# A change to a kernel

A Trainium2 kernel in raw Bass. Each change is traced through the code before it is run; then its result is given, and at the end why.

## The inputs

From the reference program:

~~~python
D_MODEL = 1024
BATCH = 1
SEQ = 256
DEPTH = 2
PLE_DIM = 256
CHUNK = 128
EPS = 1e-6
N_BRANCH = 2
M_HEADS = 4
M_QK = 128
M_V = 256
M_INNER = M_HEADS * M_V
S_INNER = 2 * D_MODEL
S_HEADDIM = 64
S_HEADS = S_INNER // S_HEADDIM
S_GROUPS = 4
S_STATE = 128
S_CONV = 4
S_CONV_DIM = S_INNER + 2 * S_GROUPS * S_STATE
D_FF = 2816
SPLIT_SIZES = (M_HEADS * M_QK, M_HEADS * M_QK, M_INNER, M_INNER, M_HEADS, M_HEADS,
               S_INNER, S_CONV_DIM, S_HEADS, N_BRANCH * D_MODEL)
D_IN = 2 * M_HEADS * M_QK + 2 * M_INNER + 2 * M_HEADS + S_INNER + S_CONV_DIM + S_HEADS + N_BRANCH * D_MODEL
kernel_name = "hybrid_mlstm_ssd_macaron_trunk"
~~~

The reference program's inputs, by name, type and shape:

~~~text
x: float32 [1, 256, 1024]
p: float32 [2, 1, 256, 256]
g_ffn1: float32 [2, 1024]
w1_ffn1: float32 [2, 1024, 2816]
w3_ffn1: float32 [2, 1024, 2816]
w2_ffn1: float32 [2, 2816, 1024]
g_mix: float32 [2, 1024]
w_in: float32 [2, 1024, 10280]
b_igate: float32 [2, 4]
b_fgate: float32 [2, 4]
g_mlstm_head: float32 [2, 4, 256]
conv_w: float32 [2, 4, 3072]
conv_b: float32 [2, 3072]
dt_bias: float32 [2, 32]
a_log: float32 [2, 32]
d_skip: float32 [2, 32]
g_ssm_out: float32 [2, 2048]
w_branch_a: float32 [2, 1024, 1024]
w_branch_b: float32 [2, 2048, 1024]
w_out: float32 [2, 1024, 1024]
g_ffn2: float32 [2, 1024]
w1_ffn2: float32 [2, 1024, 2816]
w3_ffn2: float32 [2, 1024, 2816]
w2_ffn2: float32 [2, 2816, 1024]
g_ple: float32 [2, 1024]
w_ple_gate: float32 [2, 1024, 1024]
w_ple: float32 [2, 256, 1024]
g_final: float32 [1024]
~~~

## The kernel

This version passes the check below. Parts that the changes do not touch are left out, as marked.

~~~python
from contextlib import ExitStack
import concourse.bass as bass
from concourse import mybir
F32 = mybir.dt.float32
F32R = mybir.dt.float32r
BF16 = mybir.dt.bfloat16
ALU = mybir.AluOpType
ACT = mybir.ActivationFunctionType
AX_X = mybir.AxisListType.X
P = 128
EPS = 1e-6
RING = 3
def trunk(nc, T, out):
    DEPTH, D, FF = T["w1_ffn1"].shape
    S = T["x"].shape[1]
    CH = 128
    NC = S // CH
    D_IN = T["w_in"].shape[2]
    MH = T["b_igate"].shape[1]
    MV = T["g_mlstm_head"].shape[2]
    MQK = 128
    SH = T["dt_bias"].shape[1]
    SI = T["g_ssm_out"].shape[1]
    HP = SI // SH
    SCONV, CDIM = T["conv_w"].shape[1:]
    NG = 4
    EH = SH // NG
    PLE = T["p"].shape[3]
    KD = D // P
# ... lines 30 to 44 left out
    GU = 9
    BC, QK, X01, X23, V, Z0, Z1, O, GA = range(GU)
# ... lines 47 to 61 left out
    with ctx:
        top = [nc.sbuf_base + 64 if isinstance(nc.sbuf_base, int) else 1024]
        top[0] = (top[0] + 63) // 64 * 64
        def at(name, shape, dt, off):
            n = 1
            for d in shape[1:]:
                n *= d
            n *= 2 if dt == BF16 else 4
            return nc.alloc_sbuf_tensor_at(name, shape, dt, offset=off), off + (n + 31) // 32 * 32
        def sb(name, shape, dt=F32):
            t, top[0] = at(name, shape, dt, top[0])
            return t
        def place(off, n, period=256):
            return off + (n - off) % period
        top[0] = place(top[0], 320, 1024)
        raw = [sb(f"w_raw{i}", [P, KD, NP]) for i in range(RING)]
        whi = [sb(f"w_hi{i}", [P, KD, NP], F32R) for i in range(RING)]
# ... lines 79 to 86 stand in the diff
        feat_at = top[0]
# ... lines 88 to 95 stand in the diff
        u_lo = sb("u_lo", [P, KD, S], F32R)
# ... lines 97 to 102 stand in the diff
        p_proj = y_feat[:, 8:16, :].rearrange("p a b -> p (a b)").rearrange("p (c d) -> p c d", c=NC)
        p_tok = gate_a[:, 0:2, :]
# ... lines 105 to 111 stand in the diff
        ones = sb("ones", [P, P])
# ... lines 113 to 117 left out
        wsm = sb("wsm", [P, KD, 40])
# ... lines 119 to 125 stand in the diff
        M4 = sb("M4", [P, MH, S])
        squares, _ = at("squares", [P, 2, D // 2], F32, squares_at)
# ... lines 128 to 147 left out
        seg, a = at("seg", [P, NC, EH, P], F32, a)
        xcv_at = a
        xcv, a = at("xcv", [P, 4, S], F32, a)
        bcv, a = at("bcv", [P, 2, S], F32, a)
        cs, a = at("cs", [P, EH, P], F32, a)
# ... lines 153 to 155 left out
        scT, a = at("scT", [P, NC, P], F32, a)
# ... lines 157 to 163 stand in the diff
        num, a = at("num", [P, NC, 258], F32, a)
        osg, a = at("osg", [P, 2, S], F32, a)
        late_end = a
# ... lines 167 to 176 stand in the diff
        inter = cst
        cbm, a = at("cbm", [P, NC, P], F32, a)
# ... lines 179 to 218 left out
        bank = [ctx.enter_context(nc.psum_tensor(f"bank{i}", [P, 512], F32)) for i in range(8)]
        def two(b):
            return bank[b][:, :].rearrange("p (m s) -> p m s", m=2)
        def half(q):
            return slice(q * (D // 2), (q + 1) * (D // 2))
        def chunk(c):
            return slice(c * P, (c + 1) * P)
        def four(x):
# ... lines 227 to 237 stand in the diff
            ha32_ready ha_hi_ready ha_ready group_ready group_free ysq_ready yb_hi_ready yb_ready yss_done
            yvar_ready yrms_ready merge_read mrg_ready m_hi_ready m_lo_ready ple_tanh pt_done pt_ready pp_done
            pp_ready g_fin_loaded row_bcast dve_chain pool_chain""".split()
        sem = {n: ctx.enter_context(nc.semaphore(n)) for n in names}
# ... lines 242 to 246 left out
            def add(self, ins):
                ins.then_inc(self.s, 1)
                self.n += 1
# ... lines 250 to 258 left out
        def _(sp):
# ... lines 260 to 270 left out
            def wide(k, w, lay, rows0, c0):
# ... lines 272 to 274 left out
                dst = four(raw[slot])
                sp.dma_start(dst[:, 0:2], src[:, 0:2]).then_inc(w_raw[slot], 16)
                sp.dma_start(dst[:, 2:4], src[:, 2:4]).then_inc(w_raw[slot], 16)
            def pair(k, slot, w1, w3, lay, rows0, c0):
                sp.wait_ge(sem["w_lo"], lay * NU + k + 1)
                dst = four(raw[slot])
# ... lines 281 to 339 left out
                    sp.wait_ge(sem["y_out_ready"], 2 * c + q + 1)
# ... lines 341 to 343 left out
        def _(pool):
            g_ = nc.gpsimd
# ... lines 346 to 373 left out
            def taps(g):
# ... lines 375 to 379 left out
                g_.tensor_copy(gcb[:, 2:6], par[:, bass.ds(g * 4 + 96, 4)]).then_inc(sem["taps_ready"], 1)
            def group(lay, g, first, last):
# ... lines 382 to 386 left out
                g_.tensor_copy(ghn[:, :], par[:, bass.ds(g * 2 + 136, 2)]).then_inc(sem["group_ready"], 1)
                def token_columns():
                    pool.wait_ge(sem["tok_ready"], lay * 2 + 2)
                    g_.tensor_copy(gtk[:, :].unsqueeze(2), tokc[:, :, bass.ds(g, 1)]).then_inc(sem["gtk_ready"], 1)
                token_columns()
# ... lines 392 to 407 stand in the diff
                    taps(g + 1)
                pool.wait_ge(sem["ysq_ready"], G + 1)
                g_.tensor_tensor(ysum[:, :, :], ysum[:, :, :], zs[:, :, :], ALU.add).then_inc(sem["ysum_ready"], 1)
            for lay in range(DEPTH):
# ... lines 412 to 417 stand in the diff
                group(lay, NG - 1, False, True)
# ... lines 419 to 426 left out
        def _(act):
# ... lines 428 to 455 left out
            def features(lay, n, c, order, tiles=range(KD)):
                N = lay * 4 + n
                for k in tiles:
                    if k % 4 == 0:
                        act.wait_ge(sem["uT_done"], N * 4 + 2 * c + k // 4 + 1)
                    a_.activation(U_HI[n][:, k, chunk(c)], bank[order[2 * c + k // 4]][:, chunk(k % 4)], ACT.Copy,
                                  scale=par[:, 144 + 8 * n + k:145 + 8 * n + k]).then_inc(sem["u_hi_ready"], 1)
# ... lines 463 to 477 left out
                    a_.activation(wsm_hi[:, :, :], wsm[:, :, :], ACT.Copy).then_inc(sem["wsm_hi_ready"], 1)
                mean_square(lay, n, 1)
            def row_scale(lay, n):
                act.wait_ge(sem["rB_done"], lay + 1)
                a_.activation(rB[:, :], bank[6][:, S:2 * S], ACT.Copy).then_inc(sem["rB_ready"], 1)
            def ffn(lay, f, k0):
                F = lay * 2 + f
                def silu(done_sem, done_value, c, b):
                    act.wait_ge(sem[done_sem], done_value)
                    a_.activation(sa[:, c, :], bank[6 - 2 * b + c][:, 0:NP], ACT.Silu,
                                  scale=rms[:, c:c + 1]).then_inc(sem["silu_done"], 1)
# ... lines 489 to 509 left out
                        act.wait_ge(sem["h1T_done"], F + 1)
# ... lines 511 to 527 left out
                block((FT - 3) // 2, 1, last=True)
                norm(lay, 2 * f + 1, (4, 5, 6, 7), lambda: shi(lay, k0 + U_FFN + 1))
# ... lines 530 to 543 stand in the diff
                    def scaled(u):
                        act.wait_ge(sem["evac"], lay * NE + g * GE + (SCALED.index(u) + RING + 1))
                    def values():
                        p = (FIRST if first else LATER).index(V)
                        act.wait_ge(sem["unit_done"], lay * NU + g * GU + (K_MIX + p + RING + 1))
                        for c in range(NC):
                            i = a_.activation(vtok[:, c, 0:MV], bank[p % RING][:, c * MV:(c + 1) * MV], ACT.Copy,
                                              scale=rms[:, c:c + 1])
                        i.then_inc(sem["v_ready"], 1)
# ... lines 553 to 571 stand in the diff
                    def transposed_copies():
                        act.wait_ge(sem["gtk_ready"], G + 1)
                        act.wait_ge(sem["cbm_done"], G + 1)
                        a_.activation(ktok[:, :], bank[5][:, 384:512], ACT.Copy, scale=gtk[:, 5:6])
                        a_.activation(btok[:, :], bank[5][:, 256:384], ACT.Copy).then_inc(sem["btok_ready"], 1)
                    if first:
# ... lines 578 to 581 left out
                        i.then_inc(sem["rdiag_ready"], 1)
# ... lines 583 to 585 left out
                        a_.activation(e_a[:, :], row_all[:, lay, 40:72], ACT.Exp).then_inc(sem["ea_ready"], 1)
                        act.wait_ge(sem["x_abs"], lay + 1)
# ... lines 588 to 615 stand in the diff
                        tanh_conv(2, xcv[:, 2:4, :])
                    else:
# ... lines 618 to 622 left out
                        decay(1)
# ... lines 624 to 630 stand in the diff
                        step(5)
                    scaled(Z0)
                    a_.activation(zth[:, :, :], zs[:, 0:2, :], ACT.Tanh, scale=0.5).then_inc(sem["z_tanh"], 1)
# ... lines 634 to 636 left out
                    a_.activation(cst[:, 0:257], bank[3][:, 0:257], ACT.Copy).then_inc(sem["cst_ready"], 1)
                    a_.activation(num[:, 0, 0:257], bank[4][:, 0:257], ACT.Copy).then_inc(sem["num0_ready"], 1)
                    def second_gate():
                        scaled(Z1)
                        act.wait_ge(sem["zth_ready"], G * 2 + 1)
                        a_.activation(zth[:, :, :], zs[:, 2:4, :], ACT.Tanh, scale=0.5).then_inc(sem["z_tanh"], 1)
# ... lines 643 to 647 left out
                        act.wait_ge(sem["yi_done"], G + 1)
                        a_.activation(st[:, :], bank[4][:, :], ACT.Copy).then_inc(sem["st_ready"], 1)
                    def head_squares():
                        act.wait_ge(sem["num1_ready"], G + 1)
# ... lines 652 to 668 left out
                    scaled(O)
# ... lines 670 to 683 stand in the diff
                    a_.activation(zs[:, :, :], y_feat[:, bass.ds(g * 4, 4), :], ACT.Square).then_inc(sem["ysq_ready"], 1)
                    if not first:
                        scaled(GA)
                        a_.activation(gate_a[:, bass.ds(g * 2, 2), :], gate_a[:, bass.ds(g * 2, 2), :], ACT.Tanh,
                                      scale=0.5).then_inc(sem["gate_tanh"], 1)
# ... lines 689 to 693 left out
                a_.activation(gate_a[:, 0:2, :], gate_a[:, 0:2, :], ACT.Tanh, scale=0.5).then_inc(sem["gate_tanh"], 1)
# ... lines 695 to 698 left out
                    act.wait_ge(sem["par_ready"], lay + 1)
# ... lines 700 to 714 left out
                act.wait_ge(sem["ysum_ready"], lay * NG + NG + 1)
# ... lines 716 to 721 left out
                    act.wait_ge(sem["evac"], lay * NE + (NG * GE + q + RING + 1))
                    a_.activation(gate_b[:, 2 * q:2 * q + 2, :], gate_b[:, 2 * q:2 * q + 2, :], ACT.Tanh, scale=0.5)\
                        .then_inc(sem["gate_tanh"], 1)
                act.wait_ge(sem["yB_done"], lay + 1)
                a_.activation(rB[:, :], bank[7][:, 0:S], ACT.Copy).then_inc(sem["yB_ready"], 1)
# ... lines 727 to 759 left out
                    act.wait_ge(sem["par_ready"], lay + 2)
# ... lines 761 to 771 left out
        def _(dve):
# ... lines 773 to 776 left out
            dve.sem_inc(sem["evac"], RING)
            dve.sem_inc(sem["group_free"], 1)
            dve.sem_inc(sem["merge_read"], 2)
            dve.sem_inc(sem["ysum_ready"], 1)
# ... lines 781 to 829 left out
                            dve.wait_ge(sem["res_done"], stage * 3 + 2 * c + q + 1)
# ... lines 831 to 849 left out
                    dve.wait_ge(sem["up0_done"], done_value)
# ... lines 851 to 893 left out
            def softplus_gates(lay):
                dve.wait_ge(sem["pre_ready"], lay + 1)
# ... lines 896 to 927 left out
                dve.wait_ge(sem["ea_ready"], lay + 1)
                v_.scalar_tensor_tensor(out=dA[:, :, :], in0=spx[:, :, 4:36], scalar=-1.0,
# ... lines 930 to 939 stand in the diff
                    s = slice(c * P, (c + 1) * P)
                    ch.add(v_.tensor_tensor_scan(r_b[:, s], ones[0:MH, :], bank[6][0:MH, S + c * P:S + (c + 1) * P], 0.0,
                                                 ALU.mult, ALU.subtract))
# ... lines 943 to 958 left out
                    .then_inc(sem["row_ready"], 1)
            def groups(lay):
                v_.memset(xin[:, :, :, 0:3], 0.0)
                ch.add(v_.memset(vtok[:, :, MV:MV + 1], 1.0))
                def body(g, first):
# ... lines 964 to 970 left out
                    def evac(u, dst):
                        unit_done(u)
                        v_.tensor_tensor(dst, two(place_of(u) % RING), by_token(rB[:, :]), ALU.mult).then_inc(sem["evac"], 1)
                    def taken(u):
                        dve.wait_ge(sem["evac"], lay * NE + g * GE + (SCALED.index(u) + RING + 1))
# ... lines 976 to 1011 left out
                            .then_inc(sem["cbm_done"], 1)
# ... lines 1013 to 1021 left out
                        v_.tensor_tensor(kT[:, :], bank[b][:, S:2 * S], rB[:, :], ALU.mult).then_inc(sem["evac"], 1)
                    def gate_half(i):
                        dve.wait_ge(sem["z_tanh"], G * 2 + (i + 1))
                        v_.scalar_tensor_tensor(out=zs[:, 2 * i:2 * i + 2, :], in0=zth[:, :, :], scalar=1.0,
                                                in1=zs[:, 2 * i:2 * i + 2, :], op0=ALU.add, op1=ALU.mult)\
                            .then_inc(sem["zth_ready"], 1)
# ... lines 1028 to 1033 left out
                        dve.wait_ge(sem["cum_exp"], lay + 1)
# ... lines 1035 to 1039 left out
                            .then_inc(sem["num1_ready"], 1)
                        dve.wait_ge(sem["num1_ready"], G + 1)
# ... lines 1042 to 1055 left out
                    def heads_scaled():
# ... lines 1057 to 1060 left out
                            i = v_.tensor_scalar(num[:, c, 0:MV], num[:, c, 0:MV], hsc[:, c:c + 1], None, ALU.mult)
# ... lines 1062 to 1072 stand in the diff
                        step(0)
                        dve.wait_ge(sem["rB_ready"], lay + 1)
                        dve.wait_ge(sem["small_done"], lay + 1)
                        v_.tensor_tensor(pre_row[:, :], bank[7][0:40, 0:S], rB[0:40, :], ALU.mult)\
                            .then_inc(sem["pre_row_ready"], 1)
# ... lines 1078 to 1080 left out
                        dve.wait_ge(sem["taps_ready"], G + 1)
# ... lines 1082 to 1087 stand in the diff
                        evac(X01, xin[:, 1, :, 3:])
                        silu(0, bcv[:, :, :])
# ... lines 1090 to 1100 left out
                        dve.wait_ge(sem["ysum_ready"], G + 1)
# ... lines 1102 to 1112 left out
                    else:
# ... lines 1114 to 1134 left out
                        dve.wait_ge(sem["ysum_ready"], G + 1)
# ... lines 1136 to 1141 stand in the diff
                        step(7)
                    if not first:
# ... lines 1144 to 1151 left out
                    dve.wait_ge(sem["y_done"], G + 1)
# ... lines 1153 to 1158 left out
                    dve.wait_ge(sem["zth_ready"], G * 2 + 2)
# ... lines 1160 to 1162 left out
                                            op0=ALU.mult, op1=ALU.mult).then_inc(sem["y_ready"], 1)
                    dve.wait_ge(sem["o_tanh"], G + 1)
# ... lines 1165 to 1168 left out
                    v_.tensor_tensor(osg[:, :, :], osg[:, :, :], two(3), ALU.mult).then_inc(sem["ha32_ready"], 1)
                    dve.wait_ge(sem["ha_hi_ready"], G + 1)
                    v_.tensor_tensor(ha_lo[:, bass.ds(g * 2, 2), :], osg[:, :, :],
                                     ha_hi[:, bass.ds(g * 2, 2), :].bitcast(F32), ALU.subtract).then_inc(sem["ha_ready"], 1)
# ... lines 1173 to 1179 left out
                body(0, True)
# ... lines 1181 to 1188 stand in the diff
            v_.tensor_copy(par[:, 144:176], bank[2][:, 0:32]).then_inc(sem["par_ready"], 1)
            ch.add(v_.tensor_copy(par_all[:, 1, 144:176], bank[2][:, 32:64]))
            for lay in range(DEPTH):
                if lay == 0:
                    dve.wait_ge(sem["par_ready"], lay + 1)
                    dve.wait_ge(sem["w_hi_first"], 1)
                    v_.tensor_tensor(four(wlo[0])[:, 0:2, :], four(raw[0])[:, 0:2, :], four(whi[0])[:, 0:2, :].bitcast(F32),
                                     ALU.subtract).then_inc(sem["w_lo_first"], 1)
                    low(lay, 0, 0, (4, 5, 0, 1), tiles=range(0, 4))
                    dve.wait_ge(sem["w_hi"], 1)
                    v_.tensor_tensor(four(wlo[0])[:, 2:4, :], four(raw[0])[:, 2:4, :], four(whi[0])[:, 2:4, :].bitcast(F32),
                                     ALU.subtract).then_inc(sem["w_lo"], 1)
# ... lines 1201 to 1219 left out
                dve.wait_ge(sem["wsm_hi_ready"], lay + 1)
                v_.tensor_tensor(wsm_lo[:, :, :], wsm[:, :, :], wsm_hi[:, :, :].bitcast(F32),
                                 ALU.subtract).then_inc(sem["wsm_ready"], 1)
                variance(lay, 1)
                groups(lay)
                dve.wait_ge(sem["ysum_ready"], lay * NG + NG + 1)
# ... lines 1226 to 1228 left out
                        .then_inc(sem["evac"], 1)
# ... lines 1230 to 1247 left out
                    dve.wait_ge(sem["gate_tanh"], (lay + 1) * 2 * NG)
# ... lines 1249 to 1257 left out
                    dve.wait_ge(sem["yB_ready"], lay + 1)
# ... lines 1259 to 1284 left out
                    v_.tensor_copy(par[:, 144:176], par_all[:, lay + 1, 144:176]).then_inc(sem["par_ready"], 1)
                    dve.wait_ge(sem["par_ready"], lay + 2)
# ... lines 1287 to 1301 left out
                                            in1=g_fin[:, half(q)], op0=ALU.mult, op1=ALU.mult).then_inc(sem["y_out_ready"], 1)
        @block.tensor
        def _(pe):
            mm = nc.tensor.matmul
# ... lines 1306 to 1310 left out
            def feat(slot, b, xh, xl, seeded=False, between=None, ready=None, place=KD // 2):
                for m in range(2):
                    o = bank[b][:, m * S:(m + 1) * S]
                    cs = slice(m * P, (m + 1) * P)
                    for k in range(KD):
                        if between and m == 1 and k == place:
                            between()
                        if ready is not None and m == 0:
                            pe.wait_ge(sem["u_lo_ready"], ready + k + 1)
                        for q, (w, x) in enumerate(((whi, xh), (whi, xl), (wlo, xh))):
                            i = mm(o, w[slot][:, k, cs], x[:, k, :], start=(k + q == 0 and not seeded),
                                   stop=(k == KD - 1 and q == 2 and not seeded), skip_group_check=seeded)
                i.then_inc(sem["unit_done"], 1)
            def tok(slot, b, xh, xl, between=None, ready=None):
                for c in range(NC):
                    if c and between and ready is None:
                        between()
                    o = bank[b][:, c * NP:(c + 1) * NP]
                    cs = slice(c * P, (c + 1) * P)
                    for k in range(KD):
                        if ready is not None:
                            if c == 0 and k == KD // 2:
                                between()
                            pe.wait_ge(sem["u_lo_ready"], ready + c * KD + k + 1)
                        mm(o, xh[:, k, cs], whi[slot][:, k, :], start=(k == 0), stop=False)
                        mm(o, xh[:, k, cs], wlo[slot][:, k, :], start=False, stop=False)
                        i = mm(o, xl[:, k, cs], whi[slot][:, k, :], start=False, stop=(k == KD - 1))
                i.then_inc(sem["unit_done"], 1)
# ... lines 1339 to 1342 left out
                ins.then_inc(sem["uT_done"], 1)
# ... lines 1344 to 1364 left out
                pe.wait_ge(sem["rdiag_ready"], lay + 1)
                for c in range(NC):
                    ins = mm(bank[6][:, S + c * P:S + (c + 1) * P], ones[:, :], rdiag[:, c, :], start=True, stop=True)
                ins.then_inc(sem["rB_done"], 1)
            def ffn(lay, f, k0):
# ... lines 1370 to 1375 left out
                def up(slot, b, rows0, start, gate_done=None):
                    for m in range(4):
                        o = bank[b + m // 2][:, (m % 2) * S:(m % 2 + 1) * S]
                        cs = slice(m * P, (m + 1) * P)
# ... lines 1380 to 1399 left out
                    i.then_inc(sem["h1T_done"], 1)
# ... lines 1401 to 1414 left out
                    pe.wait_ge(sem["par_ready"], 1)
# ... lines 1416 to 1422 left out
                         rest=lambda: weights(lay, k0 + 1)).then_inc(sem["up0_done"], 1)
                else:
                    weights(lay, k0 + 1)
                    wide(s[1], 6, 0, x2, 4, False, True, ready=N * 16).then_inc(sem["up0_done"], 1)
# ... lines 1427 to 1438 left out
                    up(s[0], nb, 4, False, gate_done=sem["up0_done"])
# ... lines 1440 to 1461 left out
                    down(s[2], 0, 0, q, True).then_inc(sem["res_done"], 1)
# ... lines 1463 to 1465 left out
                down(s[2], 0, 1, 0, True).then_inc(sem["res_done"], 1)
                down(s[2], 0, 1, 1, True).then_inc(sem["unit_done"], 1)
            def small(lay):
                pe.wait_ge(sem["wsm_ready"], lay + 1)
# ... lines 1470 to 1473 left out
            def small_back(lay):
                pe.wait_ge(sem["pre_row_ready"], lay + 1)
                for c in range(NC):
                    i = mm(bank[7][:, c * 40:(c + 1) * 40], pre_row[:, c * P:(c + 1) * P], ident[0:40, 0:40],
                           start=True, stop=True)
# ... lines 1479 to 1489 stand in the diff
                    i = mm(bank[6][:, r * MH:(r + 1) * MH], r_x[:, r, :], ident[0:MH, 0:MH], start=True, stop=True)
                i.then_inc(sem["row_back"], 1)
            def groups(lay):
                def body(g, first):
                    G = pe.snap(lay * NG + g)
                    order = FIRST if first else LATER
                    def evac(u, of=g):
                        if u == V:
                            pe.wait_ge(sem["v_ready"], lay * NG + of + 1)
                        else:
                            pe.wait_ge(sem["evac"], lay * NE + of * GE + (SCALED.index(u) + RING + 1))
                    def unit(u, kind):
                        p = order.index(u)
                        weights(lay, g * GU + (K_MIX + p))
                        if p >= RING:
                            evac(order[p - RING])
# ... lines 1506 to 1525 stand in the diff
                        nc.tensor.transpose(bank[5][:, 256:384], bcv[:, 0, 0:P], ident[:, :])
                        nc.tensor.transpose(bank[5][:, 384:512], kT[:, 0:P], ident[:, :]).then_inc(sem["cb_done"], 1)
# ... lines 1528 to 1534 left out
                    def chunk_heads():
# ... lines 1536 to 1538 left out
                        mm(bank[3][:, 0:257], ktok[:, :], vtok[:, 0, 0:257], start=True, stop=True)
                        mm(bank[4][:, 0:257], scT[:, 0, :], vtok[:, 0, 0:257], start=True, stop=True)
                        mm(bank[5][:, 0:257], scT[:, 1, :], vtok[:, 1, 0:257], start=True, stop=True)\
# ... lines 1542 to 1548 stand in the diff
                                                        ident[:, :])
                        i.then_inc(sem["xtr_done"], 1)
# ... lines 1551 to 1554 left out
                    def state():
                        pe.wait_ge(sem["xw_ready"], G + 1)
                        pe.wait_ge(sem["num0_ready"], G + 1)
                        mm(bank[4][:, :], btok[:, :], xwe[:, :], start=True, stop=True).then_inc(sem["yi_done"], 1)
                    def outputs(c):
                        pe.wait_ge(sem["m_ready"], G * 2 + 2)
                        if c == 1:
                            pe.wait_ge(sem["st_ready"], G + 1)
                            pe.wait_ge(sem["cs_ready"], G + 1)
# ... lines 1564 to 1578 left out
                    if first:
# ... lines 1580 to 1582 left out
                        unit(V, lambda *a: tok(*a, between=chunk1, ready=(lay * 4 + 1) * 16))
                        small(lay)
                        norm_rows(lay, 1)
# ... lines 1586 to 1601 stand in the diff
                        unit(O, feat)
# ... lines 1603 to 1607 left out
                        unit(GA, lambda *a: feat(*a, between=state_and_outputs))
                        outputs(1).then_inc(sem["y_done"], 1)
# ... lines 1610 to 1623 stand in the diff
                        inputs_transposed()
                        unit(Z1, feat)
# ... lines 1626 to 1629 left out
                        outputs(1).then_inc(sem["y_done"], 1)
# ... lines 1631 to 1646 left out
                    pe.wait_ge(sem["evac"], lay * NE + (NG * GE + (q + 1 if q != 2 else RING + 1)))
                    feat((K_GB + q) % RING, GATE_BANK[q], u_hi, u_lo)
                    if q == 1:
                        pe.wait_ge(sem["ysum_ready"], lay * NG + NG + 1)
# ... lines 1651 to 1653 left out
                pe.wait_ge(sem["ydiag_ready"], lay + 1)
                for c in range(NC):
                    i = mm(bank[7][:, c * P:(c + 1) * P], ones[:, :], rdiag[:, c, :], start=True, stop=True)
                i.then_inc(sem["yB_done"], 1)
                with nc.tensor.Fori(0, 4) as m:
                    pe.wait_ge(sem["ha_ready"], lay * NG + NG)
                    pe.wait_ge(sem["evac"], lay * NE + (NG * GE + RING + 3))
# ... lines 1661 to 1705 left out
                    out_unit(3, 0, q, stop=True).then_inc(sem["res_done"], 1)
# ... lines 1707 to 1712 left out
                out_unit(3, 1, 0, stop=True).then_inc(sem["res_done"], 1)
# ... lines 1714 to 1723 left out
                wide(s[1], 0, 0, x2, 4, False, True, ready=N * 16).then_inc(sem["gate_done"], 1)
# ... lines 1725 to 1729 left out
                wide(s[3], 1, 0, x2, 4, False, True, rest=lambda: weights(lay, K_PLE + 3)).then_inc(sem["gate_done"], 1)
# ... lines 1731 to 1754 left out
~~~

## The check

Each version is built for the chip and then run in the instruction-level simulator with its race detector on. The run must end, and the outputs must be finite and agree with the reference within bounds. A version can fail by a data race, a semaphore race, a deadlock, NaN or inf, wrong values, a read of memory that it has not written, or a refusal by the build. The simulator fills memory that was never written with NaN and refuses most reads of bytes that still belong to an earlier tile.

## Change 1, to the kernel above

~~~diff
--- before.py
+++ after.py
@@ -79,8 +79,8 @@
         wlo = [sb(f"w_lo{i}", [P, KD, NP], F32R) for i in range(RING)]
         h = sb("h", [P, NC, D])
         gate_a = sb("gate_a", [P, KD, S])
-        tri_gt_r = sb("tri_gt_r", [P, P], F32R)
-        dA_hi = sb("dA_hi", [P, NC, SH], F32R)
+        tri_le_r = sb("tri_le_r", [P, P], F32R)
+        acol = sb("acol", [P, NC, SH])
         e_a = sb("e_a", [P, SH])
         dcol = sb("dcol", [P, SI // P])
         top[0] = place(top[0], 256, 1024)
@@ -88,8 +88,12 @@
         f_hi = sb("f_hi", [P, KD, S], F32R)
         f_lo = sb("f_lo", [P, KD, S], F32R)
         top[0] = place(feat_at, 512, 1024)
+        ha_hi_at = top[0]
         ha_hi = sb("ha_hi", [P, 2 * MH, S], F32R)
+        ha_lo_at = top[0]
         ha_lo = sb("ha_lo", [P, 2 * MH, S], F32R)
+        last_group = 2 * (MH - 1) * S * 4
+        pick = [at(f"pick{b}", [P, EH // 2, P], F32R, off + last_group)[0] for b, off in enumerate((ha_hi_at, ha_lo_at))]
         top[0] = place(top[0], 512, 1024)
         token_at = top[0] + 320
         u_hi = sb("u_hi", [P, KD, S], F32R)
@@ -97,6 +101,7 @@
         top[0] = token_at
         m_hi = sb("m_hi", [P, KD, S], F32R)
         m_lo = sb("m_lo", [P, KD, S], F32R)
+        acs_at = top[0] + (NG - 1) * (SI // P // NG) * S * 4
         y_feat = sb("y_feat", [P, SI // P, S])
         U_HI, U_LO = (f_hi, u_hi, f_hi, m_hi), (f_lo, u_lo, f_lo, m_lo)
         w_ple = y_feat[:, 0:8, :].rearrange("p a b -> p (a b)").rearrange("p (k m) -> p k m", k=2)
@@ -105,7 +110,7 @@
         p_feat = gate_a[:, 2:4, :]
         g_fin = gate_a[:, 0:4, :].rearrange("p a b -> p (a b)")
         top[0] = place(top[0], 64)
-        ones_r = sb("ones_r", [P, P], F32R)
+        acs, _ = at("acs", [P, NG, S], F32R, acs_at)
         ident = sb("ident", [P, P])
         tri_le = sb("tri_le", [P, P])
         tri_gt = sb("tri_gt", [P, P])
@@ -119,7 +124,6 @@
         pre = sb("pre", [P, NC, 40])
         spx = sb("spx", [P, NC, 36])
         dA = sb("dA", [P, NC, SH])
-        dA_lo = sb("dA_lo", [P, NC, SH], F32R)
         w_end = sb("w_end", [P, SH])
         tokc = sb("tokc", [P, 6, MH])
         squares_at = top[0]
@@ -157,7 +161,7 @@
         cth, a = at("cth", [P, 2, S], F32, a)
         a = place(a, 64)
         late = a
-        xwe_at = late + NC * EH * HP * 4
+        twin = [at(f"twin{b}", [P, NC, NG, 40], F32R, late + b * 40 * NC * NG * 4)[0] for b in range(2)]
         xw, a = at("xw", [P, NC, EH * HP], F32, a)
         xwe, a = at("xwe", [P, EH * HP], F32, a)
         zs, a = at("zs", [P, 4, S], F32, a)
@@ -167,10 +171,7 @@
         st, a = at("st", [P, EH * HP], F32, a)
         xin, a = at("xin", [P, 2, 2, S + 3], F32, a)
         a = place(a, 64)
-        zth_at = a
         zth, a = at("zth", [P, 2, S], F32, a)
-        R_hi = [at(f"R_hi{b}", [P, 4, P], F32R, off)[0] for b, off in enumerate((xwe_at, zth_at))]
-        R_lo = [at(f"R_lo{b}", [P, 4, P], F32R, late + b * 4 * P * 4)[0] for b in range(2)]
         vtok, a = at("vtok", [P, NC, 258], F32, a)
         ktok, a = at("ktok", [P, P], F32, a)
         cst, a = at("cst", [P, 258], F32, a)
@@ -227,11 +228,11 @@
             return x[:, :, :].rearrange("p a b -> p (a b)").rearrange("p (k m) -> p k m", k=4)
         def rows(x):
             return x[:, :, :].rearrange("p a b -> p (a b)").rearrange("p (k m) -> p k m", k=2)
-        names = """up0_done h1T_done res_done uT_done gate_done y_out_ready rB_ready z_tanh o_tanh gate_tanh evac v_ready par_ready rdiag_ready rB_done ydiag_ready yB_done yB_ready wsm_hi_ready wsm_ready pre_row_ready pre_ready acs_exp cs_ready y_done ysum_ready
+        names = """up0_done h1T_done res_done uT_done gate_done y_out_ready rB_ready z_tanh o_tanh gate_tanh evac v_ready par_ready rdiag_ready rB_done ydiag_ready yB_done yB_ready wsm_hi_ready wsm_ready pre_row_ready pre_ready cs_ready y_done ysum_ready
             gtk_ready w_raw0 w_raw1 w_raw2 w_hi w_lo w_hi_half w_lo_half unit_done const_ready in_loaded0 in_loaded1 gains_loaded gains_tr par_taken w_first w_hi_first w_lo_first par_loaded
             wsm_loaded p_loaded out_stored rows_done m4_clear rm_ready m4_ready par_tr h_ready sq_ready var_ready rms_ready
              u_hi_ready u_lo_ready silu_done prod_done h1_hi_ready h1_ready taps_ready g_scaled g_silu s_scaled h1f_ready ffn_diag ffn_sum ffn_rB small_done x_abs sp_exp
-            dA_ready dA_split ea_ready cum_done cum_exp row_tr row_ready row_back tok_ready r_built seg_done exp_done
+            dA_ready twin_clear pick_ready dA_split acs_done acs_hi acs_ready ea_ready cum_done cum_exp row_tr row_ready row_back tok_ready seg_done exp_done
             conv_done tanh_done cv_ready scores_done d_ready p_exp pm_ready sct_ready cb_done cbm_done
             btok_ready m_ready xtr_done xw_ready heads_done cst_ready num0_ready yi_done im_done st_ready
             inter_ready num1_ready nsq_ready hvar_ready hrms_ready hn_ready hnT_done y_ready zth_ready
@@ -392,16 +393,6 @@
                 pool.wait_ge(sem["p_exp"], G + 1)
                 g_.tensor_tensor(pm[:, :, :], pm[:, :, :], tri_le[:, :].unsqueeze(1).broadcast_to([P, NC, P]),
                                  ALU.mult).then_inc(sem["pm_ready"], 1)
-                if not first:
-                    pool.wait_ge(sem["cbm_done"], G + 1)
-                    for c in range(NC):
-                        pool.wait_ge(sem["exp_done"], G * 4 + (2 * c + 2))
-                        g_.tensor_tensor(seg[:, c, :, :], seg[:, c, :, :],
-                                         cbm[:, c, :].unsqueeze(1).broadcast_to([P, EH, P]), ALU.mult)\
-                            .then_inc(sem["m_ready"], 1)
-                    pool.wait_ge(sem["acs_exp"], G * 2 + 2)
-                    g_.tensor_tensor(cs[:, :, :], cs[:, :, :], bcv[:, 1, P:2 * P].unsqueeze(1).broadcast_to([P, EH, P]),
-                                     ALU.mult).then_inc(sem["cs_ready"], 1)
                 power(G + 1, "hvar_ready", hvar[:, :], "hrms_ready", hrms[:, :])
                 if not last:
                     pool.wait_ge(sem["conv_done"], G * 3 + 3)
@@ -412,6 +403,16 @@
                 row_norm(lay * 4)
                 row_norm(lay * 4 + 1)
                 g_.memset(M4[:, :, :], 0.0).then_inc(sem["m4_clear"], 1)
+                g_.memset(acs[:, :, :].bitcast(F32), 0.0)
+                for b in range(2):
+                    i = g_.memset(twin[b][:, :, :, :].bitcast(F32), 0.0)
+                i.then_inc(sem["twin_clear"], 1)
+                for b in range(2):
+                    e = slice(b * EH // 2, (b + 1) * EH // 2)
+                    f = slice(32 + b * EH // 2, 32 + (b + 1) * EH // 2)
+                    i = g_.tensor_tensor(pick[b][:, :, :], ident[:, e].unsqueeze(2).broadcast_to([P, EH // 2, P]),
+                                         ident[:, f].unsqueeze(2).broadcast_to([P, EH // 2, P]), ALU.add)
+                i.then_inc(sem["pick_ready"], 1)
                 group(lay, 0, True, False)
                 with nc.gpsimd.Fori(1, NG - 1) as g:
                     group(lay, g, False, False)
@@ -530,14 +531,12 @@
             def groups(lay):
                 def body(g, first, last):
                     G = act.snap(lay * NG + g)
-                    def part_of(dst, part, g, c, half):
-                        for e in range(4):
-                            i = a_.activation(dst[half][:, e, :], tri_le[:, :], ACT.Copy,
-                                              scale=part[:, c, bass.ds(g * EH + (4 * half + e), 1)].bitcast(F32))
-                        return i
-                    def distances_of(g, c, half):
-                        part_of(R_hi, dA_hi, g, c, half)
-                        part_of(R_lo, dA_lo, g, c, half).then_inc(sem["r_built"], 1)
+                    def sums_high():
+                        act.wait_ge(sem["acs_done"], lay + 1)
+                        for b in range(2):
+                            i = a_.activation(acs[0:40, 2 * b:2 * b + 2, :],
+                                              bank[4 + b][0:40, :].rearrange("p (g s) -> p g s", g=2), ACT.Copy)
+                        i.then_inc(sem["acs_hi"], 1)
                     def step(p):
                         k = K_MIX + p + 2
                         hi(lay, g * GU + k, g * (GU // RING) + k // RING, k % RING)
@@ -553,19 +552,15 @@
                     def tanh_conv(i, dst):
                         act.wait_ge(sem["conv_done"], G * 3 + (i + 1))
                         a_.activation(cth[:, :, :], dst, ACT.Tanh).then_inc(sem["tanh_done"], 1)
-                    def decay(c):
-                        for b in range(2):
-                            act.wait_ge(sem["seg_done"], G * 6 + (2 * c + b + 1))
-                            a_.activation(seg[:, c, 4 * b:4 * b + 4, :],
-                                          bank[4 + 2 * c + b][:, :].rearrange("p (e t) -> p e t", e=4),
-                                          ACT.Exp).then_inc(sem["exp_done"], 1)
-                            if c == 0:
-                                distances_of(g, 1, b)
-                    def decay_from_start():
-                        for b in range(2):
-                            act.wait_ge(sem["seg_done"], G * 6 + (5 + b))
-                            a_.activation(cs[:, 4 * b:4 * b + 4, :], bank[6 + b][:, :].rearrange("p (e t) -> p e t", e=4),
-                                          ACT.Exp).then_inc(sem["acs_exp"], 1)
+                    def decay(half):
+                        act.wait_ge(sem["seg_done"], G * 2 + (half + 1))
+                        for e in range(4 * half, 4 * half + 4):
+                            for c in range(NC):
+                                a_.activation(seg[:, c, e, :], bank[4 + e // 2][:, (e % 2) * S + c * P:(e % 2) * S + (c + 1) * P],
+                                              ACT.Exp, bias=acol[:, c, bass.ds(g * EH + e, 1)])
+                        for e in range(4 * half, 4 * half + 4, 2):
+                            i = a_.activation(cs[:, e:e + 2, :], two(4 + e // 2)[:, :, P:2 * P], ACT.Exp)
+                        i.then_inc(sem["exp_done"], 1)
                     def score_exp():
                         act.wait_ge(sem["d_ready"], G + 1)
                         a_.activation(pm[:, :, :], pm[:, :, :], ACT.Exp, scale=-1.0).then_inc(sem["p_exp"], 1)
@@ -588,28 +583,29 @@
                         a_.activation(sp_b[:, :, :], sp_a[:, :, :], ACT.Exp, scale=-1.0).then_inc(sem["sp_exp"], 1)
                         step(1)
                         step(2)
-                        act.wait_ge(sem["dA_split"], lay + 1)
-                        distances_of(g, 0, 0)
-                        distances_of(g, 0, 1)
+                        act.wait_ge(sem["twin_clear"], lay + 1)
+                        sums_high()
                         step(3)
                         act.wait_ge(sem["cum_done"], lay + 1)
-                        a_.activation(w_end[:, :], bank[7][:, 0:SH], ACT.Exp).then_inc(sem["cum_exp"], 1)
+                        a_.activation(w_end[:, :], bank[7][:, 0:SH], ACT.Exp)
+                        a_.activation(acol[:, :, :], bank[7][:, 64:64 + NC * SH].rearrange("p (c h) -> p c h", c=NC), ACT.Copy,
+                                      scale=-1.0).then_inc(sem["cum_exp"], 1)
                         act.wait_ge(sem["m4_clear"], lay + 1)
                         act.wait_ge(sem["rm_ready"], lay + 1)
                         for e in range(MH):
                             i = a_.activation(M4[0:MH, e, :], r_m[:, :], ACT.Copy, scale=ident[0:MH, e:e + 1])
                         i.then_inc(sem["m4_ready"], 1)
                         step(4)
-                        decay(0)
                         act.wait_ge(sem["row_back"], lay + 1)
                         tk = bank[6][:, 0:24].rearrange("p (a h) -> p a h", a=6)
                         a_.activation(tokc[:, 0:2, :], tk[:, 0:2, :], ACT.Copy).then_inc(sem["tok_ready"], 1)
                         a_.activation(tokc[:, 2:6, :], tk[:, 2:6, :], ACT.Exp).then_inc(sem["tok_ready"], 1)
                         step(5)
-                        decay(1)
+                        act.wait_ge(sem["cum_exp"], lay + 1)
+                        decay(0)
                         tanh_conv(0, bcv[:, :, :])
                         score_exp()
-                        decay_from_start()
+                        decay(1)
                         step(6)
                         tanh_conv(1, xcv[:, 0:2, :])
                         transposed_copies()
@@ -624,7 +620,6 @@
                         tanh_conv(1, xcv[:, 0:2, :])
                         score_exp()
                         step(4)
-                        decay_from_start()
                         values()
                         tanh_conv(2, xcv[:, 2:4, :])
                         transposed_copies()
@@ -670,14 +665,6 @@
                     a_.activation(osg[:, :, :], osg[:, :, :], ACT.Tanh, scale=0.5).then_inc(sem["o_tanh"], 1)
                     if first:
                         step(9)
-                    if not last:
-                        act.wait_ge(sem["yi_done"], G + 1)
-                        act.wait_ge(sem["zth_ready"], G * 2 + 2)
-                        for half in range(2):
-                            part_of(R_hi, dA_hi, g + 1, 0, half)
-                        act.wait_ge(sem["y_done"], G + 1)
-                        for half in range(2):
-                            part_of(R_lo, dA_lo, g + 1, 0, half).then_inc(sem["r_built"], 1)
                     act.wait_ge(sem["ha32_ready"], G + 1)
                     a_.activation(ha_hi[:, bass.ds(g * 2, 2), :], osg[:, :, :], ACT.Copy).then_inc(sem["ha_hi_ready"], 1)
                     act.wait_ge(sem["y_ready"], G + 1)
@@ -930,10 +917,22 @@
                                         in1=e_a[:, :].unsqueeze(1).broadcast_to([P, NC, SH]),
                                         op0=ALU.mult, op1=ALU.mult).then_inc(sem["dA_ready"], 1)
                 dve.wait_ge(sem["dA_ready"], lay + 1)
-                ch.add(v_.tensor_copy(dA_hi[:, :, :], dA[:, :, :]))
+                dve.wait_ge(sem["twin_clear"], lay + 1)
+                by_group = dA[:, :, :].rearrange("p c (g e) -> p c g e", g=NG)
+                for r in (0, 32):
+                    ch.add(v_.tensor_copy(twin[0][:, :, :, r:r + EH], by_group))
                 ch.wait()
-                v_.tensor_tensor(dA_lo[:, :, :], dA[:, :, :], dA_hi[:, :, :].bitcast(F32), ALU.subtract)\
-                    .then_inc(sem["dA_split"], 1)
+                for r in (0, 32):
+                    i = v_.tensor_tensor(twin[1][:, :, :, r:r + EH], by_group, twin[0][:, :, :, r:r + EH].bitcast(F32),
+                                         ALU.subtract)
+                i.then_inc(sem["dA_split"], 1)
+            def sums_low(lay):
+                dve.wait_ge(sem["acs_hi"], lay + 1)
+                for b in range(2):
+                    o = acs[32:40, 2 * b:2 * b + 2, :]
+                    i = v_.tensor_tensor(o, bank[4 + b][32:40, :].rearrange("p (g s) -> p g s", g=2), o.bitcast(F32),
+                                         ALU.subtract)
+                i.then_inc(sem["acs_ready"], 1)
             def gate_rows(lay):
                 dve.wait_ge(sem["row_tr"], lay + 1)
                 for c in range(NC):
@@ -1062,11 +1061,10 @@
                         i.then_inc(sem["hn_ready"], 1)
                     def heads_weighed():
                         for c in range(NC):
-                            dve.wait_ge(sem["exp_done"], G * 4 + (2 * c + 2))
-                            v_.tensor_tensor(seg[:, c, :, :], seg[:, c, :, :],
-                                             cbm[:, c, :].unsqueeze(1).broadcast_to([P, EH, P]), ALU.mult)\
-                                .then_inc(sem["m_ready"], 1)
-                        dve.wait_ge(sem["acs_exp"], G * 2 + 2)
+                            dve.wait_ge(sem["exp_done"], G * 2 + 2)
+                            v_.scalar_tensor_tensor(out=seg[:, c, :, :], in0=seg[:, c, :, :], scalar=1.0,
+                                                    in1=cbm[:, c, :].unsqueeze(1).broadcast_to([P, EH, P]),
+                                                    op0=ALU.min, op1=ALU.mult).then_inc(sem["m_ready"], 1)
                         v_.tensor_tensor(cs[:, :, :], cs[:, :, :], bcv[:, 1, P:2 * P].unsqueeze(1).broadcast_to([P, EH, P]),
                                          ALU.mult).then_inc(sem["cs_ready"], 1)
                     if first:
@@ -1082,6 +1080,7 @@
                         evac(BC, xin[:, 0, :, 3:])
                         queries_and_keys()
                         gate_rows(lay)
+                        sums_low(lay)
                         step(3)
                         taken(BC)
                         conv(0, 0, (0, 1), bcv[:, :, :])
@@ -1136,6 +1135,7 @@
                         evac(Z0, zs[:, 0:2, :])
                         step(5)
                         weighted_inputs()
+                        heads_weighed()
                         gate_half(0)
                         step(6)
                         evac(Z1, zs[:, 2:4, :])
@@ -1181,8 +1181,7 @@
                 with nc.vector.Fori(1, NG) as g:
                     body(g, False)
             dve.wait_ge(sem["const_ready"], 2)
-            ch.add(v_.tensor_copy(tri_gt_r[:, :], tri_gt[:, :]))
-            ch.add(v_.tensor_copy(ones_r[:, :], ones[:, :]))
+            ch.add(v_.tensor_copy(tri_le_r[:, :], tri_le[:, :]))
             dve.wait_ge(sem["in_loaded0"], 16)
             dve.sem_inc(sem["h_ready"], 2)
             dve.wait_ge(sem["gains_tr"], 1)
@@ -1479,11 +1478,20 @@
                 i.then_inc(sem["pre_ready"], 1)
             def gates(lay):
                 pe.wait_ge(sem["dA_ready"], lay + 1)
-                mm(bank[7][:, 0:SH], tri_gt[:, :], dA[:, 0, :], start=True, stop=True).then_inc(sem["cum_done"], 1)
+                mm(bank[7][:, 0:SH], tri_gt[:, :], dA[:, 0, :], start=True, stop=True)
+                mm(bank[7][:, 64:64 + NC * SH], tri_le[:, :], dA[:, :, :].rearrange("p c h -> p (c h)"),
+                   start=True, stop=True).then_inc(sem["cum_done"], 1)
                 for c in range(NC):
                     nc.tensor.transpose(bank[6][0:MH, c * P:(c + 1) * P], pre[:, c, 0:MH], ident[:, :])
                     i = nc.tensor.transpose(bank[6][0:MH, S + c * P:S + (c + 1) * P], spx[:, c, 0:MH], ident[:, :])
                 i.then_inc(sem["row_tr"], 1)
+                pe.wait_ge(sem["dA_split"], lay + 1)
+                for g in range(NG):
+                    for c in range(NC):
+                        o = bank[4 + g // 2][0:40, (g % 2) * S + c * P:(g % 2) * S + (c + 1) * P]
+                        mm(o, twin[0][:, c, g, :], tri_le_r[:, :], start=True, stop=False)
+                        i = mm(o, twin[1][:, c, g, :], tri_le_r[:, :], start=False, stop=True)
+                i.then_inc(sem["acs_done"], 1)
             def gates_back(lay):
                 pe.wait_ge(sem["row_ready"], lay + 1)
                 for r in range(6):
@@ -1506,20 +1514,23 @@
                         elif not first:
                             pe.wait_ge(sem["evac"], lay * NE + g * GE + (p + 1))
                         kind((K_MIX + p) % RING, p % RING, u_hi, u_lo)
-                    def segments(c, half):
-                        pe.wait_ge(sem["r_built"], G * 4 + (2 * c + half + 1))
-                        mm(bank[4 + 2 * c + half][:, :], tri_gt_r[:, :], R_hi[half][:, :, :], start=True, stop=False)
-                        mm(bank[4 + 2 * c + half][:, :], tri_gt_r[:, :], R_lo[half][:, :, :], start=False, stop=True)\
-                            .then_inc(sem["seg_done"], 1)
-                    def from_start():
-                        for half in range(2):
-                            pe.wait_ge(sem["exp_done"], G * 4 + (3 + half))
-                            mm(bank[6 + half][:, :], ones_r[:, :], R_hi[half][:, :, :], start=True, stop=False)
-                            mm(bank[6 + half][:, :], ones_r[:, :], R_lo[half][:, :, :], start=False, stop=True)\
-                                .then_inc(sem["seg_done"], 1)
+                    def sums(half):
+                        if first:
+                            pe.wait_ge(sem["acs_ready"], lay + 1)
+                            pe.wait_ge(sem["pick_ready"], lay + 1)
+                            pe.wait_ge(sem["cum_exp"], lay + 1)
+                        elif half == 0:
+                            pe.wait_ge(sem["st_ready"], G)
+                            pe.wait_ge(sem["num1_ready"], G)
+                        else:
+                            pe.wait_ge(sem["y_ready"], G)
+                        for e in range(4):
+                            i = mm(bank[4 + 2 * half + e // 2][:, (e % 2) * S:(e % 2 + 1) * S], pick[half][:, e, :],
+                                   acs[:, bass.ds(g, 1), :].rearrange("p a b -> p (a b)"), start=True, stop=True)
+                        i.then_inc(sem["seg_done"], 1)
                     def cb():
                         pe.wait_ge(sem["cv_ready"], G * 3 + 1)
-                        pe.wait_ge(sem["exp_done"], G * 4 + 2)
+                        pe.wait_ge(sem["exp_done"], G * 2 + 1)
                         for c in range(NC):
                             cs_ = slice(c * P, (c + 1) * P)
                             mm(bank[5][:, cs_], bcv[:, 0, cs_], bcv[:, 1, cs_], start=True, stop=True)
@@ -1542,7 +1553,7 @@
                             .then_inc(sem["heads_done"], 1)
                     def inputs_transposed():
                         pe.wait_ge(sem["cv_ready"], G * 3 + 3)
-                        pe.wait_ge(sem["acs_exp"], G * 2 + 2)
+                        pe.wait_ge(sem["exp_done"], G * 2 + 2)
                         for c in range(NC):
                             for t in range(4):
                                 i = nc.tensor.transpose(bank[6 + c][:, t * P:(t + 1) * P], xcv[:, t, c * P:(c + 1) * P],
@@ -1586,16 +1597,13 @@
                         unit(BC, lambda *a: feat(*a, between=lambda: small_back(lay), place=0))
                         unit(QK, feat)
                         unit(X01, lambda *a: feat(*a, between=lambda: gates(lay), place=0))
-                        segments(0, 0)
-                        segments(0, 1)
                         unit(X23, feat)
                         gates_back(lay)
                         evac(QK)
                         scores()
                         pe.wait_ge(sem["tok_ready"], lay * 2 + 2)
-                        segments(1, 0)
-                        segments(1, 1)
-                        unit(Z0, lambda *a: feat(*a, between=from_start))
+                        sums(0)
+                        unit(Z0, lambda *a: feat(*a, between=lambda: sums(1)))
                         cb()
                         unit(Z1, feat)
                         chunk_heads()
@@ -1610,14 +1618,12 @@
                         heads_back()
                     else:
                         unit(BC, feat)
-                        unit(QK, lambda *a: feat(*a, between=lambda: segments(0, 0)))
-                        segments(0, 1)
-                        unit(X01, lambda *a: feat(*a, between=lambda: segments(1, 0)))
-                        segments(1, 1)
+                        unit(QK, lambda *a: feat(*a, between=lambda: sums(0)))
+                        unit(X01, lambda *a: feat(*a, between=lambda: sums(1)))
                         evac(QK)
                         scores()
                         unit(X23, feat)
-                        unit(V, lambda *a: tok(*a, between=from_start))
+                        unit(V, tok)
                         cb()
                         unit(Z0, feat)
                         chunk_heads()
~~~

### Trace

1. Hunks in order.
- Allocation: `tri_gt_r` becomes `tri_le_r`; `dA_hi` becomes `acol` (F32, same shape). `pick[0..1]` overlays the last 2 KiB of `ha_hi` and `ha_lo`; `acs` overlays the tail of `y_feat`. `ones_r` and `dA_lo` go. `twin[0..1]` overlays `xw`; `R_hi` and `R_lo` go.
- Semaphores: `acs_exp` and `r_built` go; `twin_clear pick_ready acs_done acs_hi acs_ready` come.
- Pool: decay products leave; three memsets and two `pick` adds arrive.
- ACT: `sums_high`, a new `decay(half)`, `acol`; the next-group R build goes.
- DVE: twin split, `sums_low`, `heads_weighed` in every group, with a `min`.
- PE: cumulative sums into banks 4, 5 and 7; `sums(half)` into banks 4 to 7; changed waits in `cb` and `inputs_transposed`.

2. Do the overlays fit? S=256, NG=4, EH=8, SI=2048. `last_group` = 2·3·256·4 = 6144; `pick` takes 4·128·4 = 2048, ending at 8192, the end of `ha_hi`. `acs_at` is `y_feat` + 3·4·256·4 = 12288; `acs` takes 4·256·4 = 4096, ending at 16384, the end of `y_feat`. Each twin is 2·4·40·4 = 1280 bytes, so both end at `late`+2560, inside `xw`'s 4096. The carriers are unchanged and the static total falls.

3. Who else uses those bytes while they live? `pick` and `acs` must survive until group 3's `sums(1)`. Group g writes `ha_hi[:, bass.ds(g * 2, 2), :]` and `y_feat[:, bass.ds(g * 4, 4), :]`, so groups 0 to 2 stop at plane 5 and plane 11. Group 3 reaches the overlays only at its tail: DVE's `y` write follows `y_done`, on a PE instruction after `sums(1)`, and the Skill's TensorE page gives matmuls completing in program order. `ha_hi` waits for `ha32_ready`, later still. `xw` is written after `xtr_done`, on a later PE instruction than the twin reads.

4. Can Pool's writes reach FFN1's features too soon? `pick` overlaps `f_hi`/`f_lo`. Pool writes after `row_norm(lay * 4 + 1)`, the statistic of the stream that FFN1 produced, so FFN1's up matmuls precede it. The same chain puts layer 1's `acs` memset behind layer 0's `p_proj`. The body of `row_norm` is left out; no printed line contradicts this.

5. Are all 128 contraction rows of `acs` defined? Pool memsets all; ACT writes rows 0:40 from bank rows 0:40, all written because the stationary operand has 40 columns. Twin columns 8:32 are zeros from the memset. DVE rewrites rows 32:40 from PSUM and SBUF operands both starting at partition 32, with only one PSUM input. ACT and DVE wait on `twin_clear`, attached to the last memset; each Q7 core runs its shares in order and completion needs all eight, so the earlier memsets have landed. PE inherits the order through `acs_ready`.

6. Arithmetic. `twin` gives sum over s≤t of dA, hi plus lo, accumulated as start then continuation with no other start between. Rows r and 32+r are equal; hi goes to r, the residue to 32+r. `pick[b][:, e]` selects row 4b+e plus row 32+4b+e: b=0 gives 0..3 and 32..35, b=1 gives 4..7 and 36..39. So every partition of the result holds acs[t]. `acol` is the negated column sum, and `exp(acs[t] + acol[s])` is the sum over s<j≤t, the old exponent for t≥s. For t<s the old path gave exp(0)=1. The new exponent is positive there and may reach inf, but `op0=ALU.min` with 1.0 returns 1 before `cbm` multiplies. The old value 1 already relied on `cbm` being masked. An inf can stand in `seg`, yet it is consumed by the min and yields no NaN.

7. Bank indices. `sums(0)` writes banks 4, 5 and `sums(1)` banks 6, 7, two heads per bank at columns 0 and 256. `decay` reads `bank[4 + e // 2]` at (e%2)·256 + c·128: e=0 in bank 4, e=3 in bank 5 at 256, e=7 in bank 7 at 256. `cs` takes columns 128:256 of each head, chunk 1, as before. Several `start=True` matmuls share a bank, but each completes alone, so cleared bits lose nothing. Bank 7 receives columns 0:32 and 64:128 the same way.

8. PSUM order in group 0. Banks 4, 5 held transposed features; V's `u_lo_ready` waits precede `gates` on PE. PE's sums then go to ACT (`acs_done`), DVE (`acs_hi`) and PE (`acs_ready`), serially. Bank 7 is released by `cum_exp`, after ACT reads it into `w_end` and `acol`; bank 6 by `tok_ready` at lay*2+2. `gates` overwrites bank 7 columns 64:80, where `pre` stood, but `dA_ready` follows from `pre`'s consumption.

9. Later groups. `sums(0)` needs `st_ready` ≥ G and `num1_ready` ≥ G, the values after group G−1: bank 4's `st` copy and DVE's num1 step. Bank 5's transposes were read before `btok_ready`. `sums(1)` needs `y_ready` ≥ G. Are y outputs in banks 6, 7? Those lines are left out; the old code released 6, 7 only after ACT's `y_ready` wait, which agrees.

10. Counts. `seg_done` and `exp_done` rise twice per group; at G=0 the waits are 1, 2, at G=3 7, 8, at G=7 15, 16. `cb` takes G*2+1, since bank 5 belongs to half 0; `inputs_transposed` takes G*2+2, since banks 6, 7 belong to half 1. `m_ready` rises twice and `cs_ready` once, now from DVE alone.

11. Deadlock in group 0? PE's `gates` sits in X01, whose high weights come from ACT `step(1)`, before `sums_high`. DVE's split needs only `dA_ready` and Pool's memset, and Pool reaches that before `group`. ACT `sums_high` waits on PE, DVE `sums_low` on ACT, then DVE `step(3)` feeds Z0, which PE reaches after `sums(0)`. X23's high part is ACT `step(2)`, also before `sums_high`; its DVE counterpart is in left-out lines above the hunk. `decay(0)` waits on `sums(0)`, `decay(1)` on the one inside Z0. No cycle appears. In later groups PE's wait for `y_ready` meets a DVE increment that stands before `o_tanh` and `ha32_ready`.

12. Same-engine reads. ACT reads `acol` after waiting `cum_exp`. DVE reads `cbm`, which DVE wrote, in `heads_weighed` without its own wait. The Skill's VectorE page warns that the `DRAIN` after every DVE op does not protect this. `weighted_inputs` stands just before, on `xtr_done`; PE issues that after `chunk_heads`, which uses `ktok`, copied by ACT after `cbm_done`. That orders it. The twin hi copies are followed by `ch.wait()`.

13. WAR on `seg` and `cs`: ACT writes them after `seg_done`, on PE matmuls after the previous group's `outputs(1)`. Pool's dropped `cbm_done` and `exp_done` waits guarded only the moved products.

14. Weighing. No printed line gives a certain or likely fault. The riskiest new access is `sums` writing banks 4 to 7 across the group boundary, closed by `pe.wait_ge(sem["st_ready"], G)`, `num1_ready` and `y_ready`. Residual doubt lies in inf held in `seg`, unseen arena aliases and unseen bank users. The forecast is a pass.

Verdict before the run: it passes the check (chance of passing: 77 in 100).

### Result

The version produced NaN or inf.

~~~text
NonfiniteError: dt.float32@bank5_set:[[512, 128], [1, 128]]_acted has 40 nonfinite elements, 0.244140625%
~~~

## Trying a fix

The message names one ACT result: `bank5_set`, 128 partitions by 128 columns, 40 of 16384 elements nonfinite. In `decay` that is the new `ACT.Exp` of one head, e=2 or 3, with bias `acol`. Its exponent is acs[t] - acs[s], positive for t<s; past about 88.7 fp32 exp is inf. Forty elements fit the far corner of that triangle, where t and s lie furthest apart. Step 6 foresaw the inf but trusted `op0=ALU.min`, which runs on DVE after ACT has already produced it. The repair must clamp the exponent before Exp. Relu of acs[s] - acs[t], then Exp with scale -1.0, does so on ACT and leaves PSUM ownership alone. Exp of `cs` needs no clamp: its sums are never positive.

~~~diff
--- before.py
+++ after.py
@@ -233,5 +233,5 @@
             wsm_loaded p_loaded out_stored rows_done m4_clear rm_ready m4_ready par_tr h_ready sq_ready var_ready rms_ready
              u_hi_ready u_lo_ready silu_done prod_done h1_hi_ready h1_ready taps_ready g_scaled g_silu s_scaled h1f_ready ffn_diag ffn_sum ffn_rB small_done x_abs sp_exp
-            dA_ready twin_clear pick_ready dA_split acs_done acs_hi acs_ready ea_ready cum_done cum_exp row_tr row_ready row_back tok_ready seg_done exp_done
+            dA_ready twin_clear pick_ready dA_split acs_done acs_hi acs_ready ea_ready cum_done cum_exp row_tr row_ready row_back tok_ready seg_done seg_floor exp_done
             conv_done tanh_done cv_ready scores_done d_ready p_exp pm_ready sct_ready cb_done cbm_done
             btok_ready m_ready xtr_done xw_ready heads_done cst_ready num0_ready yi_done im_done st_ready
@@ -557,8 +557,13 @@
                         for e in range(4 * half, 4 * half + 4):
                             for c in range(NC):
-                                a_.activation(seg[:, c, e, :], bank[4 + e // 2][:, (e % 2) * S + c * P:(e % 2) * S + (c + 1) * P],
-                                              ACT.Exp, bias=acol[:, c, bass.ds(g * EH + e, 1)])
+                                i = a_.activation(seg[:, c, e, :], bank[4 + e // 2][:, (e % 2) * S + c * P:(e % 2) * S + (c + 1) * P],
+                                                  ACT.Relu, scale=-1.0, bias=acol[:, c, bass.ds(g * EH + e, 1)])
+                        i.then_inc(sem["seg_floor"], 1)
                         for e in range(4 * half, 4 * half + 4, 2):
-                            i = a_.activation(cs[:, e:e + 2, :], two(4 + e // 2)[:, :, P:2 * P], ACT.Exp)
+                            a_.activation(cs[:, e:e + 2, :], two(4 + e // 2)[:, :, P:2 * P], ACT.Exp)
+                        act.wait_ge(sem["seg_floor"], G * 2 + (half + 1))
+                        for c in range(NC):
+                            i = a_.activation(seg[:, c, 4 * half:4 * half + 4, :], seg[:, c, 4 * half:4 * half + 4, :],
+                                              ACT.Exp, scale=-1.0)
                         i.then_inc(sem["exp_done"], 1)
                     def score_exp():
@@ -590,5 +595,5 @@
                         a_.activation(w_end[:, :], bank[7][:, 0:SH], ACT.Exp)
                         a_.activation(acol[:, :, :], bank[7][:, 64:64 + NC * SH].rearrange("p (c h) -> p c h", c=NC), ACT.Copy,
-                                      scale=-1.0).then_inc(sem["cum_exp"], 1)
+                                      scale=1.0).then_inc(sem["cum_exp"], 1)
                         act.wait_ge(sem["m4_clear"], lay + 1)
                         act.wait_ge(sem["rm_ready"], lay + 1)
~~~

With `acol` now +acs[s], Relu stores the negated clamped exponent, so Exp stays at or below 1 and cannot overflow. `seg_floor` rises twice per group, so G * 2 + (half + 1) orders ACT's read of its own `seg`; `exp_done` still follows every bank read. One semaphore is added, no memory. The remaining risk is a second fault in later groups, such as a left-out bank user behind `sums`, which the early stop would have hidden. A pass is likelier than not. Chance of passing: 75 in 100.

The patched version passed the check.

The run confirms that bounding the exponent before `ACT.Exp` removes the nonfinite result and that the check finds no second fault behind it; the patched version was not run on a chip. The patch cures the overflow. It gives up the single activation per block: ACT now makes a Relu pass, waits on `seg_floor` and makes an Exp pass. With `seg` at most 1, the `op0=ALU.min` in `heads_weighed` is redundant.

## Why change 1 failed

The deciding rule, as the message shows it, is that an activation's result must be finite where it is produced, even when a later instruction would bound it. The check's listing of NaN or inf as a failure points to it. Before the change the R-matrix form gave exponent 0 for t < s, so nothing on the masked side could overflow.

On a chip (not run), the `min` would likely return 1 from inf or any large value, so likely only the checker objects.

The trace in hindsight. Step 6 went wrong. It derived that the exponent "is positive there and may reach inf", then closed on "`op0=ALU.min` with 1.0 returns 1" and "yields no NaN". That assumed that only final outputs are judged, though the check lists NaN or inf as a failure without that limit. The printed `ACT.Exp` line with the unmasked `acol` bias, and the later `min` on another engine, were enough to doubt it.

Step 14 listed "inf held in `seg`" as mere residual doubt, though it was the fault that the run met. Its sentence "No printed line gives a certain or likely fault" was false: the printed `ACT.Exp` line gave one.

Step 12 stated that `weighted_inputs` waits on `xtr_done`; its body is not printed, so that closure was not shown. Step 9 asked about unseen y outputs and closed by analogy with the old waits. The patched version kept both orders and passed.

To carry over. When a masked exponent is replaced by a difference of cumulative sums that can overflow the exponential on the masked-out side, bound the exponent there before the exponential; a clamp on a later instruction does not keep the intermediate finite.
